# A change to a kernel

A Trainium2 kernel in raw Bass. Each change is traced through the code before it is run; then its result is given, and at the end why.

## The inputs

From the reference program:

~~~python
D_MODEL = 1024
BATCH = 1
SEQ = 256
DEPTH = 1
HEAD_DIM = 64
N_HEADS_A = D_MODEL // (2 * HEAD_DIM)
N_HEADS_B = D_MODEL // (2 * HEAD_DIM)
WIDTH_A = N_HEADS_A * HEAD_DIM
WIDTH_B = N_HEADS_B * HEAD_DIM
MIX_WIDTH = WIDTH_A + WIDTH_B
N_IDX_HEADS = 8
IDX_DIM = 64
TOPK_MAX = 256
D_FF = 2816
N_BUCKETS = 32
MAX_DISTANCE = 128
SPARSE_BLOCK = 32
SB_BLOCK = 128
N_SUBLAYERS = 3
N_MOD = 3 * N_SUBLAYERS
EPS = 1e-6
IN_SIZES = [WIDTH_A, WIDTH_A, WIDTH_A, N_IDX_HEADS * IDX_DIM, IDX_DIM, N_IDX_HEADS,
            WIDTH_B, WIDTH_B, WIDTH_B]
IN_COLS = sum(IN_SIZES)
IN_SPLITS = list(np.cumsum(IN_SIZES)[:-1])
FOURIER_GROUPS = 4
FOURIER_WIDTH = D_MODEL // 2
FOURIER_GROUP_DIM = FOURIER_WIDTH // FOURIER_GROUPS
MLA_HEADS = 8
QK_NOPE_DIM = 64
QK_ROPE_DIM = 32
V_HEAD_DIM = (D_MODEL // 2) // MLA_HEADS
Q_LORA_RANK = 384
KV_LORA_RANK = 256
Q_BLOCK = 128
ROPE_THETA = 10000.0
NORM_EPS = 1e-6
N_ADA = 9
SPLIT_1 = FOURIER_WIDTH
SPLIT_2 = SPLIT_1 + Q_LORA_RANK
def setup_inputs(seed=0):
    out = dict(first_inputs(seed))
    for name, value in second_inputs(seed + 1).items():
        if name != "x":
            out[name + "_2"] = value
    return out
def setup_inputs(seed=0):
    import zlib
    import numpy as np
    out = dict(_drawn_inputs(seed))
    spreads = {}
    factors = {'g_out_a': 5.218,
     'g_out_b': 5.179,
     'ada_b_2': 4.914,
     'ffn1_norm_2': 8.0,
     'mix_norm_2': 8.0,
     'q_norm_2': 8.0,
     'w_q_up_2': 8.0,
     'kv_norm_2': 8.0,
     'w_kv_up_2': 3.713,
     'w_mla_out_2': 3.765,
     'ffn2_norm_2': 55.033,
     'final_norm_2': 8.753}
    for name, (base, spread) in spreads.items():
        noise = np.random.default_rng([zlib.crc32(name.encode()), seed]).standard_normal(out[name].shape)
        drawn = base * np.exp(spread * noise) if base else spread * noise
        out[name] = __import__('jax').numpy.asarray(drawn.astype(out[name].dtype))
    for name, factor in factors.items():
        out[name] = (out[name] * factor).astype(out[name].dtype)
    return out
~~~

## The kernel

This version passes the check below. Parts that the changes do not touch are left out, as marked.

~~~python
from contextlib import ExitStack
import concourse.bass as bass
from concourse import mybir
F32 = mybir.dt.float32
F32R = mybir.dt.float32r
I32 = mybir.dt.int32
ALU = mybir.AluOpType
ACT = mybir.ActivationFunctionType
AX = mybir.AxisListType
P = 128
D = 1024
S = 256
T = S // P
KD = D // P
F = 2816
FC = 256
NC = F // FC
NB = 512
PIECE = 2048
# ... lines 20 to 35 left out
QL, KVL = 384, 256
def program(nc, a, out):
    ctx = ExitStack()
    with ctx:
# ... lines 40 to 43 left out
        x_res = sb("x_res", [P, T, D])
        y_row = sb("y_row", [P, T, D])
        nT = sb("nT", [P, KD, S])
# ... lines 47 to 55 left out
        gate = sb("gate", [P, 2, D])
# ... lines 57 to 65 left out
        stat = sb("stat", [P, 64])
# ... lines 67 to 73 left out
        ps = ctx.enter_context(nc.psum_tensor("ps", [P, 8, NB], F32))
# ... lines 75 to 103 left out
        wi = stat[:, 32:48]
# ... lines 105 to 109 left out
        bias = nT
# ... lines 111 to 161 left out
        h_done = sem("h_done")
# ... lines 163 to 167 left out
        down_done = sem("down_done")
        fsq_done = sem("fsq_done")
        dve_step = sem("dve_step")
# ... lines 171 to 198 left out
        A0 = {"F0": 0, "M1": NC, "F1": NC + 8, "F2": 2 * NC + 8, "M2": 3 * NC + 8, "F3": 4 * NC + 8}
        B0 = {"F0": 0, "M1": NC, "F1": NC + 9, "F2": 2 * NC + 9, "M2": 3 * NC + 9, "F3": 3 * NC + 21}
        D0 = {"F0": 0, "M1": NC, "F1": NC + 2, "F2": 2 * NC + 2, "M2": 3 * NC + 2, "F3": 3 * NC + 4}
        FFN = ["F0", "F1", "F2", "F3"]
        ffn_w = {
            "F0": (a["w_ffn_gate"][0, 0], a["w_ffn_up"][0, 0], a["w_ffn_down"][0, 0]),
            "F1": (a["w_ffn_gate"][0, 1], a["w_ffn_up"][0, 1], a["w_ffn_down"][0, 1]),
# ... lines 206 to 208 left out
        NORM = {"F0": 0, "M1": 1, "F1": 2, "F2": 3, "M2": 4, "F3": 5, "end": 6}
        w1, w2 = a["w_ada"][0], a["ada_w_2"][0]
        ada_steps = {
            "F0": [(w1, 2 * D, 3 * D, 0, 0), (w1, 6 * D, 2 * D, 0, D)],
            "F1": [(w1, 8 * D, D, 0, 0), (w2, 0, 2 * D, 1, 0)],
# ... lines 214 to 217 left out
        col_sums = {
# ... lines 219 to 221 left out
            "F1 late": [(ADA, 1, 0, 3), (ADA + D, 1, 1, 3)],
# ... lines 223 to 228 left out
        gates = {
            "F0": [(0, b1[2 * D:3 * D], 0, a["g_post"][0, 0], 0.5), (3 * D, b1[5 * D:6 * D], 1, a["g_post"][0, 1], 1.0)],
            "F1": [(0, b1[8 * D:9 * D], 0, a["g_post"][0, 2], 0.5)],
# ... lines 232 to 234 left out
        n_gates = {"F0": 0, "F1": 2, "F2": 3, "F3": 5}
        n_buf = {"F0": (0, 0), "F1": (1, 1), "F2": (2, 1), "F3": (3, 2)}
        n_ada = {"F0": 4, "F1": 14, "F2": 22, "F3": 32}
# ... lines 238 to 249 left out
        for stage, after in (("F0", "M1"), ("M1", "F1"), ("F1", "F2"), ("F2", "M2"), ("M2", "F3"), ("F3", "end")):
            if stage == "M1":
                RMS += ["index keys", "M1 out b", "M1 out a"]
            if stage == "M2":
                RMS += ["q latent", "kv latent"]
            if stage in ("F0", "M1", "F1"):
                RMS += [f"post {stage} {t}" for t in range(T)]
            RMS += [f"{after} {t}" for t in range(T)]
        TR = {"F0": 0, "M1": 1, "O1": 2, "F1": 3, "F2": 4, "M2": 5, "O2": 6, "F3": 7}
# ... lines 259 to 269 left out
        def down_piece(f, c):
            if isinstance(c, int) and c == NC - 1:
                return SLOT_A, A0[f] + NC - 1
# ... lines 273 to 278 left out
        def piece1(half, g):
            if half:
                return SLOT_B, B0["M1"] + g
            return (SLOT_D, D0["M1"]) if g == 0 else (SLOT_A, A0["M1"] + g - (1 if g < KI else 0))
        ki_piece = SLOT_A, A0["M1"] + KI - 1
        out1 = {(1, 0): (SLOT_B, B0["M1"] + 7), (1, 1): (SLOT_D, D0["M1"] + 1),
                (0, 0): (SLOT_A, A0["M1"] + 7), (0, 1): (SLOT_B, B0["M1"] + 8)}
# ... lines 286 to 288 left out
        def output_at(stage, t):
            return (4, 2)[t] if stage[0] == "M" else 4 + 2 * t
        def x_junk(half):
            return sil[:].rearrange("p t n -> p (t n)") if half == 0 else gate[:, 0, 0:NB]
        prob4 = prob.rearrange("p a (b n) -> p (a b) n", n=NB)
        def rms_ready(e, name):
            e.wait_ge(rms_done, RMS.index(name) + 1)
        def output_ready(e, stage, t):
            if stage[0] == "F" and t == 0:
                e.wait_ge(down_done, FFN.index(stage) + 1)
            elif stage[0] == "F":
                used(e, down_piece(stage, NC - 1))
            elif t == 0:
                e.wait_ge(mix_half, 1 if stage == "M1" else 2)
            else:
                e.wait_ge(w_used[SLOT_B], B0["F1" if stage == "M1" else "F3"])
        block = ctx.enter_context(nc.Block())
        @block.sync
        def _(sp):
# ... lines 308 to 313 left out
            def load(s, use, parts):
                raw_free(s, use)
                for dst, src in parts:
                    sp.dma_start(dst, src).then_inc(raw_loaded[s], 16)
            def load_k4(s, use, src, k0, c0, n, nk=4):
                dst = slot(w_raw, s, nk * n).rearrange("p (k n) -> p k n", n=n)
                m = nk // 2
                load(s, use, [(dst[:, 0:m], src[:, k0:k0 + m, c0:c0 + n]),
                              (dst[:, m:nk], src[:, k0 + m:k0 + nk, c0:c0 + n])])
            def load_gu(f, half, c):
# ... lines 324 to 327 left out
                for g, w in enumerate((wg, wu)):
                    src = w.rearrange("(k p) n -> p k n", p=P)[:, 4 * half:4 * half + 4, bass.ds(c * FC, FC)]
                    sp.dma_start(dst[:, :, g, :], src).then_inc(raw_loaded[s], 16)
            def load_down(f, c):
                s, use = down_piece(f, c)
                src = ffn_w[f][2].rearrange("(c p) n -> p c n", p=P)
                dst = w_raw[:, s, :].rearrange("p (k n) -> p k n", n=D)
                raw_free(s, use)
                for j in range(2):
                    sp.dma_start(dst[:, j], src[:, bass.ds(c * 2 + j, 1), :].rearrange("p a n -> p (a n)")
                                 if not isinstance(c, int) else src[:, c * 2 + j, :]).then_inc(raw_loaded[s], 16)
            def load_ada(f, half, j):
# ... lines 340 to 342 left out
                src = w.rearrange("(p j) n -> p j n", j=KD)
                wait(sp, ada_done[half], j + n_ada[f])
                settle(j)
                sp.dma_start(ada_raw[:, half, 0:n], src[:, bass.ds(j, 1), c0:c0 + n].rearrange("p a n -> p (a n)")
                             if not isinstance(j, int) else src[:, j, c0:c0 + n]).then_inc(ada_loaded[half], 16)
# ... lines 348 to 356 left out
            def ffn_loads(f, next_a, next_b):
                load_gu(f, 0, 1)
                load_gu(f, 1, 1)
                wait(sp, h_done, 2 * NORM[f])
# ... lines 361 to 369 left out
                load_down(f, NC - 3)
                for i, (_, b, buf, post, _) in enumerate(gates[f]):
                    sp.dma_start(gate[:, buf, :], b.rearrange("(a n) -> a n", a=1).broadcast_to([P, D]))\
                        .then_inc(gate_loaded[buf], 16)
                    if post is not None:
                        sp.dma_start(post_gain[:, i, :], post.rearrange("(a n) -> a n", a=1).broadcast_to([P, D]))\
# ... lines 376 to 378 left out
                load_gu(f, 0, NC - 1)
                load_gu(f, 1, NC - 1)
                load_down(f, NC - 2)
                load_ada_rest(f, 2)
                load_ada_rest(f, 3)
                load_down(f, NC - 1)
# ... lines 385 to 390 left out
            src = w1.rearrange("(p j) n -> p j n", j=KD)
            def load_first(j):
# ... lines 393 to 395 left out
                sp.dma_start(first_raw[:, j % 3, :].rearrange("p (j n) -> p j n", n=D), src[:, row:row + 2, m * D:(m + 1) * D])\
# ... lines 397 to 399 left out
            for t in range(T):
                sp.dma_start(x_res[:, t, :], a["x"][0, t * P:(t + 1) * P, :]).then_inc(x_loaded, 16)
# ... lines 402 to 410 left out
            def load2(name):
# ... lines 412 to 416 left out
                elif what == "q_up":
                    dst = slot(w_raw, s, 3 * QL).rearrange("p (k n) -> p k n", n=QL)
                    src = a["w_q_up_2"][0].rearrange("(k p) n -> p k n", p=P)[:, :, h * QL:(h + 1) * QL]
                    load(s, use, [(dst[:, 0:2], src[:, 0:2]), (dst[:, 2:3], src[:, 2:3])])
# ... lines 421 to 430 left out
            for i in range(1, len(GROUPS1)):
# ... lines 432 to 436 left out
                if i == KI:
                    sp.wait_ge(n_lo, 4 * (TR["M1"] + 1))
# ... lines 439 to 445 left out
            load_gu("F1", 0, 0)
            load_gu("F1", 1, 0)
            ffn_loads("F1", lambda: load_gu("F2", 0, 0), lambda: load_gu("F2", 1, 0))
            ffn_loads("F2", lambda: load2("q 0"), lambda: load2("q 1"))
            sp.wait_ge(h_done, 2 * NORM["M2"])
# ... lines 451 to 465 left out
            for t in range(T):
                sp.wait_ge(y_ready, 12 + t + 1)
                sp.dma_start(out[0, t * P:(t + 1) * P, :], y_row[:, t, :]).then_inc(out_stored, 16)
            sp.wait_ge(out_stored, 16 * T)
        @block.gpsimd
        def _(pool):
# ... lines 472 to 479 left out
            def zero_acc(f):
                wait(pool, h_done, 2 * NORM[f])
                if f == "F0":
                    pool.wait_ge(toe_stored, 16)
                elif f == "F2":
                    pool.wait_ge(gate_out, 6)
                    pool.wait_ge(cols_out, COLS.index("F1 late") + 1)
                for half, (_, _, n, _, at) in enumerate(ada_steps[f]):
                    pool.memset(mod_acc[:, half, 0:at + n], 0.0).then_inc(acc_zero, 1)
            def rms(name, dst, ss, s, v):
                pool.wait_ge(s, v)
                pool.tensor_scalar(ss, ss, EPS, None, ALU.add).then_inc(pool_step, 1)
# ... lines 492 to 494 left out
            def norm_rms(f):
                for t in range(T):
                    rms(f"{f} {t}", stat[:, 8 + t:9 + t], stat[:, t:t + 1], sq_done, 2 * NORM[f] + 1 + t)
            def post_rms(f):
                for t in range(T):
                    rms(f"post {f} {t}", stat[:, 10 + t:11 + t], stat[:, 2 + t:3 + t], fsq_done,
                        2 * {"F0": 0, "M1": 1, "F1": 2}[f] + 1 + t)
# ... lines 502 to 505 left out
            norm_rms("M1")
            rms("index keys", stat[:, 14:16], stat[:, 12:14], ki_sq, 1)
# ... lines 508 to 522 left out
            rms("M1 out b", stat[:, 12:14], stat[:, 4:6], osq_done, 2)
            pool.wait_ge(sel_ready, 1)
            causal(diag(work), 2, OFF).then_inc(mask_ready, 1)
            rms("M1 out a", stat[:, 14:16], stat[:, 6:8], osq_done, 4)
            post_rms("M1")
            norm_rms("F1")
            zero_acc("F1")
            post_rms("F1")
# ... lines 531 to 533 left out
            rms("q latent", stat[:, 48:50], stat[:, 4:6], lat_sq, 4)
            rms("kv latent", stat[:, 50:52], stat[:, 6:8], lat_sq, 4)
# ... lines 536 to 540 left out
        def _(act):
# ... lines 542 to 550 left out
            def norm_squares(f):
                r = NORM[f]
                for t in range(T):
                    if r:
                        act.wait_ge(h_done, 2 * r - 1 + t)
                    else:
                        act.wait_ge(x_loaded, 16 * T)
                    act.activation(y_row[:, t, :], x_res[:, t, :], ACT.Square, scale=D ** -0.5, accum_out=stat[:, t:t + 1]).then_inc(sq_done, 1)
            def norm_hi(r):
                for j in range(KD // 2):
                    act.wait_ge(n_ready, 8 * r + 2 * j + 2)
                    copy(nT_hi[:, 2 * j:2 * j + 2, :], nT[:, 2 * j:2 * j + 2, :]).then_inc(n_hi, 1)
            def body(f, c, down=True, gu=True, nxt=PIECE):
                i = FFN.index(f) * NC
                if down and gu:
                    split_hi(*down_piece(f, c - 1))
                    act.wait_ge(h_ready, c + i)
                    copy(hT_hi[:], h_act[:]).then_inc(ht_hi, 1)
                elif down:
                    act.wait_ge(h_ready, c + i)
                    copy(nT_hi[:, 0:2, :], h_act[:]).then_inc(ht_hi, 1)
                    if nxt:
                        split_hi(SLOT_D, D0[f] + NC, nxt)
                if gu:
                    if isinstance(c, int) and c == NC - 1:
                        split_hi(*down_piece(f, c))
                    else:
                        split_hi(*gate_up(f, 0, c + 1))
                    used(act, gate_up(f, 1, c))
                    wait(act, h_ready, c + i)
                    b = 2 if isinstance(c, int) and c == 0 else 0
                    act.activation(sil[:], ps[:, b, :].rearrange("p (k n) -> p k n", n=S), ACT.Silu).then_inc(silu_done, 1)
                    if nxt:
                        split_hi(*gate_up(f, 1, c + 1), nxt)
            def ffn(f, nxt=PIECE):
                if f in ("F1", "F3"):
                    split_hi(*gate_up(f, 1, 0))
                norm(f)
                body(f, 0, down=False)
                body(f, 1)
                with act.Fori(2, NC - 1) as c:
                    body(f, c)
                body(f, NC - 1, nxt=nxt)
                body(f, NC, gu=False, nxt=nxt)
            def residual_sq(stage):
# ... lines 596 to 602 stand in the diff
            for blk, rows in enumerate((
                [("b_ada", 72), ("g_pre", 24), ("g_out_a", 4), ("g_out_b", 4)],
                [("ada_b_2", 72), ("ffn1_norm_2", 8), ("mix_norm_2", 8), ("ffn2_norm_2", 8), ("q_norm_2", 3), ("kv_norm_2", 2)],
            )):
                at = 0
                for name, n in rows:
                    v = a[name]
                    v = v.rearrange("a b n -> (a b n)") if len(v.shape) == 3 else v.rearrange("a n -> (a n)")
                    act.dma_start(vec_rows[at:at + n, blk, :], v.rearrange("(r q) -> r q", q=P)).then_inc(small_loaded, 16)
                    at += n
            act.dma_start(gki[:], a["g_kidx"].broadcast_to([P, DH])).then_inc(small_loaded, 16)
            act.dma_start(freq[:], a["inv_freq"].broadcast_to([P, 16])).then_inc(small_loaded, 16)
            act.dma_start(pos_i[:], a["positions_2"].rearrange("a (t p) -> p (a t)", p=P), allow_slow_non_contiguous=True)\
                .then_inc(small_loaded, 16)
            for h in range(H):
# ... lines 618 to 624 left out
            norm("M1")
# ... lines 626 to 634 left out
            def out_squares(half, i):
                for t in range(T):
                    wait(act, osq_done, 2 * i + t - 1)
                    act.activation(x_junk(t), y_row[:, t, half * NB:(half + 1) * NB], ACT.Square, scale=NB ** -0.5,
                                   accum_out=stat[:, 4 + 2 * i + t:5 + 2 * i + t]).then_inc(osq_done, 1)
# ... lines 640 to 678 left out
            for h in range(H):
                for t in range(T):
                    act.wait_ge(lmax_ready, h + 1)
                    cols = slice(0, S) if t else slice(S, CAUSAL)
                    act.activation(z_sb[:, h, cols], z_sb[:, h, cols], ACT.Exp,
                                   bias=stat[:, 16 + 2 * h + t:17 + 2 * h + t],
# ... lines 685 to 697 left out
            for j in range(2):
                act.wait_ge(n_ready, 8 * TR["O1"] + 2 * j + 6)
                copy(nT_hi[:, 2 * j:2 * j + 2, :], nT[:, 2 * j:2 * j + 2, :]).then_inc(n_hi, 1)
            split_hi(*gate_up("F1", 0, 0))
            residual_sq("M1")
            ffn("F1")
            residual_sq("F1")
            ffn("F2", nxt=4 * QL)
# ... lines 706 to 727 left out
            for t in range(T):
                wait(act, lat_sq, 2 * t)
                act.activation(x_junk(0)[:, 0:QL], lat[:, t, 0:QL], ACT.Square, scale=QL ** -0.5,
                               accum_out=stat[:, 4 + t:5 + t]).then_inc(lat_sq, 1)
                act.activation(x_junk(1)[:, 0:KVL], lat[:, t, QL:QL + KVL], ACT.Square, scale=KVL ** -0.5,
                               accum_out=stat[:, 6 + t:7 + t]).then_inc(lat_sq, 1)
# ... lines 734 to 748 left out
            copy(x_hi[:, 0:3, :], nT[:, 0:3, :]).then_inc(lat_hi, 1)
# ... lines 750 to 758 left out
            copy(x_hi[:, 4:8, :], nT[:, 4:8, :]).then_inc(f_hi, 1)
# ... lines 760 to 767 left out
            for h in range(H):
# ... lines 769 to 771 left out
                for t in range(T):
                    act.activation(prob4[:, h % 4, t * S:(t + 1) * S], ps[:, 4 + h % 3, t * S:(t + 1) * S], ACT.Exp,
                                   bias=stat[:, 16 + 2 * h + t:17 + 2 * h + t],
# ... lines 775 to 779 left out
            copy(x_hi[:, 0:4, :], nT[:, 0:4, :]).then_inc(omT_hi, 1)
# ... lines 781 to 784 left out
            for j in range(KD // 2):
                act.wait_ge(n_ready, 8 * TR["O2"] + 2 * j + 2)
                copy(nT_hi[:, 2 * j:2 * j + 2, :], nT[:, 2 * j:2 * j + 2, :]).then_inc(n_hi, 1)
# ... lines 788 to 793 left out
            ffn("F3", nxt=0)
            for t in range(T):
                act.wait_ge(h_done, 11 + t)
                act.activation(y_row[:, t, :], x_res[:, t, :], ACT.Square, scale=D ** -0.5, accum_out=stat[:, t:t + 1]).then_inc(sq_done, 1)
        @block.vector
        def _(dve):
            steps = [0]
            def link(ins):
                steps[0] += 1
                ins.then_inc(dve_step, 1)
                dve.wait_ge(dve_step, steps[0])
# ... lines 805 to 808 left out
            def norm(f):
# ... lines 810 to 812 left out
                batch = {"F0": "start", "M1": "F0 late", "F2": "F1 late", "M2": "F2 late"}.get(f)
# ... lines 814 to 816 left out
                norm_out(TR[f], lambda k, src: (dve.tensor_scalar(nT[:, k, :], src, cols[:, 0, k:k + 1], cols[:, 1, k:k + 1],
                                                              ALU.mult, ALU.add)))
            def norm_rows(f):
                for t in range(T):
                    rms_ready(dve, f"{f} {t}")
                    dve.tensor_scalar(y_row[:, t, :], x_res[:, t, :], stat[:, 8 + t:9 + t], None, ALU.mult).then_inc(y_ready, 1)
            def norm_out(r, scaled):
                def lo(j):
                    dve.wait_ge(n_hi, 4 * r + j + 1)
                    dve.tensor_tensor(nT_lo[:, 2 * j:2 * j + 2, :], nT[:, 2 * j:2 * j + 2, :],
# ... lines 827 to 834 left out
            def mods_out(batch):
                dve.wait_ge(acc_cols, COLS.index(batch) + 1)
                for i, (_, blk, m, r) in enumerate(col_sums[batch]):
                    src = ps[:, cols_bank(batch), KD * i:KD * i + KD]
                    b = vec_col[:, blk, KD * m:KD * m + KD]
                    if m % 3 == 0:
                        last = dve.tensor_tensor(mod_col[:, r, 1, :], src, b, ALU.add)
                        link(last)
                    else:
                        g = gain_at.get(r, (0, 72))
                        link(dve.tensor_tensor(mod_col[:, r, 0, :], src, b, ALU.add))
                        link(dve.scalar_tensor_tensor(mod_col[:, r, 0, :], mod_col[:, r, 0, :], 1.0,
                                                      vec_col[:, g[0], g[1]:g[1] + KD], ALU.add, ALU.mult))
                dve.sem_inc(cols_out, 1)
            def gate_half(f, i, half):
                _, _, buf, post, factor = gates[f][i]
                n = 2 * (n_gates[f] + i) + half
                v = gate[:, buf, half * NB:(half + 1) * NB]
                dve.wait_ge(gate_loaded[buf], 16 * (n_buf[f][buf] + 1))
                dve.wait_ge(acc_gate, n + 1)
                link(dve.tensor_tensor(v, ps[:, 2 + half, :], v, ALU.add))
                if post is None:
                    dve.tensor_scalar(v, v, factor, None, ALU.mult).then_inc(gate_out, 1)
                else:
                    dve.wait_ge(post_loaded[i], 16 * {"F0": 1, "F1": 2}[f])
                    dve.scalar_tensor_tensor(v, v, factor, post_gain[:, i, half * NB:(half + 1) * NB],
                                             ALU.mult, ALU.mult).then_inc(gate_out, 1)
            def ada(f, half, j):
# ... lines 863 to 869 left out
                dve.scalar_tensor_tensor(acc, ada_raw[:, half, 0:n], cj, acc, ALU.mult, ALU.add).then_inc(ada_done[half], 1)
            def rest(f, step):
                if f not in ada_rest:
                    return
                blk, half = ada_rest[f][2], step % 2
                acc = mod_acc[:, 1, 0:D]
                dve.wait_ge(ada_loaded[half], 16 * (n_ada[f] - 3 + KD + step // 2))
                if step:
                    dve.wait_ge(ada_done[1 - half], n_ada[f] + KD + (step + 1) // 2)
                link(dve.scalar_tensor_tensor(acc, ada_raw[:, half, 0:D], c_act[:, blk, 2 * step:2 * step + 1], acc,
                                              ALU.mult, ALU.add))
                dve.scalar_tensor_tensor(acc, ada_raw[:, half, D:2 * D], c_act[:, blk, 2 * step + 1:2 * step + 2], acc,
                                         ALU.mult, ALU.add).then_inc(ada_done[half], 1)
            def body(f, c, down=True, gu=True, nxt=PIECE, mods=False, hooks=((), (), ())):
                i = FFN.index(f) * NC
                if down and gu:
                    split_lo(*down_piece(f, c - 1))
                    dve.wait_ge(ht_hi, c + i)
                    dve.tensor_tensor(hT_lo[:], h_act[:], hT_hi[:].bitcast(F32), ALU.subtract).then_inc(ht_lo, 1)
                    for hook in hooks[0]:
                        hook()
                    if mods:
                        ada(f, 0, c - 1)
                    for hook in hooks[1]:
                        hook()
                    if mods:
                        ada(f, 1, c - 1)
                elif down:
                    dve.wait_ge(ht_hi, c + i)
                    dve.tensor_tensor(nT_lo[:, 0:2, :], h_act[:], nT_hi[:, 0:2, :].bitcast(F32), ALU.subtract).then_inc(ht_lo, 1)
                    if nxt:
                        split_lo(SLOT_D, D0[f] + NC, nxt)
                if gu:
                    if isinstance(c, int) and c == NC - 1:
                        split_lo(*down_piece(f, c))
                    else:
                        split_lo(*gate_up(f, 0, c + 1))
                    dve.wait_ge(silu_done, c + i + 1)
                    wait(dve, ht_lo, c + i)
                    b = 3 if isinstance(c, int) and c == 0 else 1
                    dve.tensor_tensor(h_act[:], ps[:, b, :].rearrange("p (k n) -> p k n", n=S), sil[:], ALU.mult)\
                        .then_inc(h_ready, 1)
                    if nxt:
                        split_lo(*gate_up(f, 1, c + 1), nxt)
                for hook in hooks[2]:
                    hook()
            def ffn(f, nxt=PIECE):
                norm(f)
                if f != "F2":
                    split_lo(*gate_up(f, 1, 0))
                body(f, 0, down=False)
                dve.wait_ge(acc_zero, 1 + {"F0": 2, "F1": 4, "F2": 6, "F3": 7}[f])
                with dve.Fori(1, KD + 1) as c:
                    body(f, c, mods=True)
                body(f, NC - 2, hooks=([lambda: rest(f, 0)],
                                       [lambda: mods_out(f"{f} early")] if f"{f} early" in COLS else (),
                                       [lambda: rest(f, 1), lambda: gate_half(f, 0, 0)]))
                body(f, NC - 1, nxt=nxt, hooks=([lambda: rest(f, 2)], [lambda: gate_half(f, 0, 1)], [lambda: rest(f, 3)]))
                body(f, NC, gu=False, nxt=nxt)
            def residual(stage, buf, post):
# ... lines 930 to 943 stand in the diff
                    dve.tensor_copy(vec_col[:, b, 0:VECS[b]], ps[:, 7, b * P:b * P + VECS[b]]).then_inc(vec_ready, 1)
            dve.wait_ge(rel_loaded, 32)
            dve.tensor_copy(rel_bc[0:BUCKETS], rel_in[0:BUCKETS, :].rearrange("p (h o) -> p h o", o=1)
                            .broadcast_to([BUCKETS, H, P])).then_inc(rel_ready, 1)
            dve.wait_ge(c_ready, 1)
            dve.wait_ge(acc_zero, 1)
            for j in range(KD):
                dve.wait_ge(first_loaded[j % 3], 16 * (j // 3 + 1))
                if j:
                    dve.wait_ge(ada_done[(j - 1) % 2], (j - 1) // 2 + 1)
                m, row = j // 4, 2 * (j % 4)
                acc = first_acc[:, m * D:(m + 1) * D]
                link(dve.scalar_tensor_tensor(acc, first_raw[:, j % 3, 0:D], c_act[:, 0, row:row + 1], acc, ALU.mult, ALU.add))
                dve.scalar_tensor_tensor(acc, first_raw[:, j % 3, D:2 * D], c_act[:, 0, row + 1:row + 2], acc,
                                         ALU.mult, ALU.add).then_inc(ada_done[j % 2], 1)
                if j == 4:
# ... lines 960 to 964 left out
            norm("M1")
            gate_half("F0", 1, 0)
            gate_half("F0", 1, 1)
# ... lines 968 to 975 left out
            for t in range(T):
                link(dve.tensor_copy(kw_row[:, t, :], ps[:, 4 + t, 0:72]))
                link(dve.tensor_scalar(wi[:, t * H:(t + 1) * H], kw_row[:, t, 64:72], (H * DH) ** -0.5, None, ALU.mult))
            link(dve.scalar_tensor_tensor(ki2[:, :, 0:DH], kw_row[:, :, 0:DH], 1.0 / DH, kw_row[:, :, 0:DH], ALU.mult, ALU.mult))
            dve.tensor_reduce(stat[:, 12:14], ki2[:, :, 0:DH], AX.X, ALU.add).then_inc(ki_sq, 1)
            rms_ready(dve, "index keys")
            for t in range(T):
                for half in range(2):
                    link(dve.scalar_tensor_tensor(ki2[:, t, half * DH:(half + 1) * DH], kw_row[:, t, 0:DH], stat[:, 14 + t:15 + t],
# ... lines 985 to 990 left out
            dve.scalar_tensor_tensor(u_sb[:], z_sb[:], 0.0, e_sb[:], ALU.max, ALU.add).then_inc(u_ready, 1)
            split_lo(*piece1(0, 4))
            for h in range(H):
                dve.wait_ge(idx_relu, h + 1)
                for t in (1, 0):
# ... lines 996 to 999 left out
                    else:
                        dve.wait_ge(idx_acc, 2 * h)
                        dve.scalar_tensor_tensor(score[:, cols], relu[:, h % 4, cols], w, score[:, cols],
                                                 ALU.mult, ALU.add).then_inc(idx_acc, 1)
            def topk(first, last):
                for r in range(first, last):
                    for t in (1, 0):
                        cols = slice(0, S) if t else slice(S, CAUSAL)
                        src = score if r == 0 else work
                        dve.max(stat[:, 48 + 8 * t:56 + 8 * t], src[:, cols]).then_inc(top_found, 1)
                    for t in (1, 0):
                        cols = slice(0, S) if t else slice(S, CAUSAL)
                        src = score if r == 0 else work
                        dve.wait_ge(top_found, 2 * r + 2 - t)
                        dve.match_replace(out=work[:, cols], in_to_replace=stat[:, 48 + 8 * t:56 + 8 * t],
                                          in_values=src[:, cols], imm_value=DONE).then_inc(top_taken, 1)
# ... lines 1016 to 1029 stand in the diff
                dve.wait_ge(ob_mm, 1)
                dve.tensor_copy(y_row[:, t, NB:2 * NB], ps[:, 4 + t, :]).then_inc(ob_out, 1)
            topk(5, TOPK // 8)
            dve.tensor_scalar(work[:], work[:], DONE, OFF, ALU.not_equal, ALU.mult).then_inc(sel_ready, 1)
            rms_ready(dve, "M1 out b")
            for t in range(T):
                v = y_row[:, t, NB:2 * NB]
                link(dve.tensor_scalar(v, v, stat[:, 12 + t:13 + t], None, ALU.mult))
            dve.sem_inc(ob_ready, 1)
            dve.wait_ge(bias_loaded, 16 * H)
            dve.wait_ge(mask_ready, 1)
            dve.wait_ge(r_mm, H)
            for cols, src in ((slice(0, S), bias[:, :, :]), (slice(S, CAUSAL), bias[:, :, P:S])):
                w = work[:, cols]
                n = w.shape[1]
                link(dve.tensor_tensor(u_sb[:, :, cols], src, w.rearrange("p (o n) -> p o n", o=1).broadcast_to([P, H, n]), ALU.add))
# ... lines 1046 to 1060 left out
            for h in range(H):
                dve.wait_ge(l_mm, h + 1)
                link(dve.scalar_tensor_tensor(z_sb[:, h, :], ps[:, 4 + h % 4, 0:CAUSAL], DH ** -0.5, u_sb[:, h, :],
                                              ALU.mult, ALU.add))
                dve.sem_inc(l_out, 1)
                for t in range(T):
                    cols = slice(0, S) if t else slice(S, CAUSAL)
                    m = stat[:, 16 + 2 * h + t:17 + 2 * h + t]
                    link(dve.tensor_reduce(m, z_sb[:, h, cols], AX.X, ALU.max, negate=True))
# ... lines 1070 to 1072 left out
            link(dve.reciprocal(trig[:, 1, :, 0:H], trig[:, 0, :, 0:H]))
# ... lines 1074 to 1076 left out
            for t in range(T):
                rs = trig[:, 1, t, 0:H].rearrange("p (h o) -> p h o", o=1).broadcast_to([P, H, DH])
                dve.tensor_tensor(y_row[:, t, 0:NB].rearrange("p (h d) -> p h d", d=DH),
                                  ps[:, t, :].rearrange("p (h d) -> p h d", d=DH), rs, ALU.mult).then_inc(oa_out, 1)
            rms_ready(dve, "M1 out a")
            for t in range(T):
                v = y_row[:, t, 0:NB]
                link(dve.tensor_scalar(v, v, stat[:, 14 + t:15 + t], None, ALU.mult))
            dve.sem_inc(o_ready, 1)
            out_half(6, 0, 2, nT)
            out_lo(0, 2, nT)
            split_lo(*out1[0, 1])
            split_lo(*gate_up("F1", 0, 0))
            residual("M1", 1, True)
            ffn("F1")
            residual("F1", 0, True)
            ffn("F2", nxt=4 * QL)
            residual("F2", 0, False)
            norm("M2")
            gate_half("F2", 1, 0)
            gate_half("F2", 1, 1)
# ... lines 1098 to 1101 left out
            link(dve.tensor_copy(pos_f[:], pos_i[:]))
            for t in range(T):
                link(dve.tensor_scalar(angle[:, t, :], freq[:], pos_f[:, t:t + 1], None, ALU.mult))
            link(dve.tensor_scalar(trig[:, 3], angle[:], 0.15915494309189535, ROUND, ALU.mult, ALU.add))
            link(dve.tensor_scalar(trig[:, 3], trig[:, 3], ROUND, None, ALU.subtract))
            for part in TWO_PI:
                link(dve.scalar_tensor_tensor(angle[:], trig[:, 3], -part, angle[:], ALU.mult, ALU.add))
# ... lines 1109 to 1111 left out
            rms_ready(dve, "kv latent")
            for t in range(T):
                dve.tensor_scalar(lat[:, t, 0:QL], lat[:, t, 0:QL], stat[:, 48 + t:49 + t], None, ALU.mult).then_inc(lat_ready, 1)
                dve.tensor_scalar(lat[:, t, QL:QL + KVL], lat[:, t, QL:QL + KVL], stat[:, 50 + t:51 + t], None, ALU.mult)\
# ... lines 1116 to 1119 left out
            link(dve.tensor_tensor(trig[:, 4], trig[:, 2], trig[:, 2], ALU.mult))
            link(dve.tensor_scalar(trig[:, 4], trig[:, 4], -2.0, 1.0, ALU.mult, ALU.add))
            dve.wait_ge(lat_tr, 1)
            for k in (3, 4, 0, 1, 2):
                src = ps[:, (6, 6, 7, 7, 5)[k], (k % 2) * S:(k % 2 + 1) * S]
                dst = nT[:, k, :] if k < 3 else h_act[:, k - 3, :]
                dve.tensor_scalar(dst, src, vec_col[:, 1, 96 + k:97 + k], None, ALU.mult).then_inc(lat_out, 1)
# ... lines 1127 to 1131 left out
            def rotate(x1, x2, o1, o2, tmp, co, si):
                link(dve.tensor_tensor(tmp[:, 0], x1, co, ALU.mult))
                link(dve.tensor_tensor(tmp[:, 1], x2, si, ALU.mult))
                link(dve.tensor_tensor(tmp[:, 2], x2, co, ALU.mult))
                link(dve.tensor_tensor(tmp[:, 3], x1, si, ALU.mult))
                link(dve.tensor_tensor(o1, tmp[:, 0], tmp[:, 1], ALU.subtract))
                link(dve.tensor_tensor(o2, tmp[:, 2], tmp[:, 3], ALU.add))
# ... lines 1139 to 1145 left out
            for t in range(T):
                kr = k_row[:, t, :].rearrange("p (h d) -> p h d", d=QH)
                for o, src in ((QK, k_rot), (QK + 16, k_rot2)):
                    link(dve.tensor_copy(kr[:, :, o:o + 16], src[:, t, :].rearrange("p (o r) -> p o r", o=1).broadcast_to([P, H, 16])))
            lo2("q_up 0")
            dve.wait_ge(lat_hi, 2)
            dve.tensor_tensor(x_lo[:, 0:3, :], nT[:, 0:3, :], x_hi[:, 0:3, :].bitcast(F32), ALU.subtract).then_inc(lat_lo, 1)
            dve.wait_ge(up_out, 4)
            for t in range(T):
                kr = k_row[:, t, :].rearrange("p (h d) -> p h d", d=QH)
                link(dve.tensor_copy(kr[:, :, 0:QK], kv_row[:, t, :].rearrange("p (h d) -> p h d", d=P)[:, :, 0:QK]))
# ... lines 1157 to 1174 left out
            for g in range(4):
                dve.tensor_copy(nT[:, 4 + g, :], ps[:, 4 + g // 2, (g % 2) * S:(g % 2 + 1) * S]).then_inc(f_out, 1)
            lo2("g2 1")
            dve.wait_ge(f_hi, 1)
            dve.tensor_tensor(x_lo[:, 4:8, :], nT[:, 4:8, :], x_hi[:, 4:8, :].bitcast(F32), ALU.subtract).then_inc(f_lo, 1)
            lo2("g3 0")
            lo2("fourier 0")
            def softmax_max(h):
                dve.wait_ge(s_mm, h + 1)
                m = stat[:, 16 + 2 * h:18 + 2 * h]
# ... lines 1185 to 1200 left out
            link(dve.reciprocal(trig[:, 2, :, 0:H], trig[:, 0, :, 0:H]))
            dve.wait_ge(om_mm, H)
            for t in range(T):
                rs = trig[:, 2, t, 0:H].rearrange("p (h o) -> p h o", o=1).broadcast_to([P, H, DH])
                dve.tensor_tensor(y_row[:, t, 0:NB].rearrange("p (h d) -> p h d", d=DH),
# ... lines 1206 to 1211 left out
            def gate_yb(n):
# ... lines 1213 to 1215 left out
                v = y_row[:, :, n * NB:(n + 1) * NB]
                b = 2 - 2 * n
                link(dve.tensor_tensor(v, ps[:, b:b + 2, :], sig[:, :, D + n * NB:D + (n + 1) * NB], ALU.mult))
                dve.tensor_tensor(v, v, sig[:, :, n * NB:(n + 1) * NB], ALU.add).then_inc(yb_out, 1)
# ... lines 1220 to 1222 left out
            for k in range(4):
                dve.tensor_copy(nT[:, k, :], ps[:, 6 + k // 2, (k % 2) * S:(k % 2 + 1) * S]).then_inc(omT_out, 1)
            dve.wait_ge(omT_hi, 1)
            dve.tensor_tensor(x_lo[:, 0:4, :], nT[:, 0:4, :], x_hi[:, 0:4, :].bitcast(F32), ALU.subtract).then_inc(omT_lo, 1)
# ... lines 1227 to 1229 left out
            def y_out(j):
                dve.wait_ge(n_tr, 4 * TR["O2"] + j + 1)
                for i in range(2):
                    dve.tensor_copy(nT[:, 2 * j + i, :], ps[:, 6 + j % 2, i * S:(i + 1) * S]).then_inc(n_ready, 1)
            def y_lo(j):
                dve.wait_ge(n_hi, 4 * TR["O2"] + j + 1)
                k = slice(2 * j, 2 * j + 2)
                dve.tensor_tensor(nT_lo[:, k, :], nT[:, k, :], nT_hi[:, k, :].bitcast(F32), ALU.subtract).then_inc(n_lo, 1)
# ... lines 1238 to 1253 left out
            ffn("F3", nxt=0)
            residual("F3", 0, False)
            dve.wait_ge(post_loaded[0], 48)
            for t in range(T):
                rms_ready(dve, f"end {t}")
                dve.scalar_tensor_tensor(y_row[:, t, :], x_res[:, t, :], stat[:, 8 + t:9 + t], post_gain[:, 0, :],
                                         ALU.mult, ALU.mult).then_inc(y_ready, 1)
        @block.tensor
        def _(pe):
# ... lines 1263 to 1268 left out
            def norm_transposes(ready):
                for j in range(KD // 2):
                    for k in (2 * j, 2 * j + 1):
                        for t in range(T):
                            if j == 0 and k == 0:
                                ready(t)
                            last = pe.transpose(ps[:, 4 + j, (k % 2) * S + t * P:(k % 2) * S + (t + 1) * P],
                                                y_row[:, t, k * P:(k + 1) * P], ident[:])
# ... lines 1277 to 1305 left out
            def body(f, c, down=True, gu=True, first_norm=None, first=False, hooks=((), (), ())):
                i = FFN.index(f) * NC
                first_chunk = isinstance(c, int) and c == 0
                bank = 2 if first_chunk else 0
                def gate_up_half(half):
                    s, use = gate_up(f, half, c)
                    weights(s, use)
                    col_group(s, half, bank, first_norm).then_inc(w_used[s], 1)
                if gu:
                    if not (isinstance(c, int) and c <= 1):
                        pe.wait_ge(h_ready, c + i)
                    gate_up_half(0)
                for hook in hooks[0]:
                    hook()
                if gu:
                    gate_up_half(1)
                for hook in hooks[1]:
                    hook()
                if down:
                    s, use = down_piece(f, c - 1)
                    weights(s, use)
                    pe.wait_ge(ht_lo, c + i)
                    last_chunk = not gu
                    xh, xl = (nT_hi, nT_lo) if last_chunk else (hT_hi, hT_lo)
                    for t in range(T):
                        for j in range(2):
                            for n in range(2):
                                last = mm3(ps[:, 4 + 2 * t + n, :], xh[:, j, t * P:(t + 1) * P], xl[:, j, t * P:(t + 1) * P],
                                           w_hi[:, s, j * D + n * NB:j * D + (n + 1) * NB],
                                           w_lo[:, s, j * D + n * NB:j * D + (n + 1) * NB],
                                           start=(first and j == 0), stop=(last_chunk and j == 1))
                        if last_chunk and t == 0:
                            last.then_inc(down_done, 1)
                    last.then_inc(w_used[s], 1)
                for hook in hooks[2]:
                    hook()
            def sum_columns(batch, acc):
                n, f, bank = COLS.index(batch), batch.split()[0], cols_bank(batch)
                if n:
# ... lines 1345 to 1347 left out
                    if bank == 0:
                        pe.wait_ge(h_ready, (FFN.index(f) + 1) * NC)
# ... lines 1350 to 1372 left out
            def ffn(f):
# ... lines 1374 to 1376 left out
                body(f, 0, down=False, first_norm=TR[f])
                body(f, 1, first=True)
                with pe.Fori(2, NC - 2) as c:
                    body(f, c)
                body(f, NC - 2, hooks=([lambda: sum_columns(f"{f} early", acc_flat)] if f"{f} early" in COLS else (),
                                       [lambda: sum_gate(f, 0, 0)], ()))
                body(f, NC - 1, hooks=([lambda: sum_gate(f, 0, 1)], (), ()))
                body(f, NC, gu=False)
# ... lines 1385 to 1404 left out
            norm("M1")
# ... lines 1406 to 1418 left out
            group_half(0, 0, TR["M1"])
            group_half(0, 1, TR["M1"])
            pe.wait_ge(gate_out, 2 * n_gates["F1"])
# ... lines 1422 to 1485 left out
            def out_transposes(half, bank):
                for j in range(2):
                    for i in range(2):
                        for t in range(T):
                            last = pe.transpose(ps[:, bank + j, i * S + t * P:i * S + (t + 1) * P],
                                                y_row[:, t, half * NB + (2 * j + i) * P:half * NB + (2 * j + i + 1) * P], ident[:])
# ... lines 1492 to 1524 left out
            banks = [[ps[:, output_at("M1", t) + n, :] for t in range(T)] for n in range(2)]
# ... lines 1526 to 1541 left out
            ffn("F1")
# ... lines 1543 to 1602 left out
            for i in range(8):
                src = k_row if i < 4 else q_row
# ... lines 1605 to 1608 left out
                for j in range(2):
                    h = 2 * (i % 4) + j
                    for t in range(T):
                        last = pe.transpose(ps[0:QH, 4 + i % 4, j * S + t * P:j * S + (t + 1) * P],
                                            src[:, t, h * QH:(h + 1) * QH], ident[:])
# ... lines 1614 to 1659 left out
            for k in range(4):
                for t in range(T):
                    last = pe.transpose(ps[:, 6 + k // 2, (k % 2) * S + t * P:(k % 2) * S + (t + 1) * P],
                                        y_row[:, t, k * P:(k + 1) * P], ident[:])
# ... lines 1664 to 1671 left out
            def y_transposes(half):
                pe.wait_ge(yb_out, half + 1)
                for j in range(2):
                    for i in range(2):
# ... lines 1676 to 1678 left out
                        for t in range(T):
                            last = pe.transpose(ps[:, 6 + j, i * S + t * P:i * S + (t + 1) * P],
                                                y_row[:, t, k * P:(k + 1) * P], ident[:])
# ... lines 1682 to 1741 left out
~~~

## The check

Each version is built for the chip and then run in the instruction-level simulator with its race detector on. The run must end, and the outputs must be finite and agree with the reference within bounds. A version can fail by a data race, a semaphore race, a deadlock, NaN or inf, wrong values, a read of memory that it has not written, or a refusal by the build. The simulator fills memory that was never written with NaN and refuses most reads of bytes that still belong to an earlier tile. The race detector takes semaphore waits and drains, with what follows from them, as order. Queue order serves between TensorE's matmuls and transposes, except in the row-tile case below; on another engine it does not order a compute instruction's write after an earlier compute instruction's read, whatever the distance. It also counts as data races, when nothing orders them, two engines on one PSUM bank and 32-partition quadrant, reads included; two matmuls from different row tiles of one tiling mode into one bank and quadrant; and two Pool instructions in which different Q7 cores both read or both write the same 16 partitions, the cores being counted from each operand's start partition. A wait on an engine's compute instruction covers its earlier compute instructions. Most reads of SBUF or PSUM bytes last written under another tensor's name are refused, padding included.

## Change 1, to the kernel above

~~~diff
--- before.py
+++ after.py
@@ -596,7 +596,8 @@
                 for t in range(T):
                     output_ready(act, stage, t)
                     b = output_at(stage, t)
-                    act.activation(y_row[:, t, :], ps[:, b:b + 2, :].rearrange("p b n -> p (b n)"),
+                    junk = nT[:, 4 * t:4 * t + 4, :].rearrange("p k n -> p (k n)")
+                    act.activation(junk, ps[:, b:b + 2, :].rearrange("p b n -> p (b n)"),
                                    ACT.Square, scale=D ** -0.5, accum_out=stat[:, 2 + t:3 + t]).then_inc(fsq_done, 1)
             act.wait_ge(c_loaded, 32)
             act.activation(c_act[:], c_in[:], ACT.Silu).then_inc(c_ready, 1)
@@ -930,14 +931,14 @@
                 for t in range(T):
                     b = output_at(stage, t)
                     src = ps[:, b:b + 2, :].rearrange("p b n -> p (b n)")
+                    output_ready(dve, stage, t)
+                    link(dve.tensor_tensor(y_row[:, t, :], src, gate[:, buf, :], ALU.mult))
                     if post:
                         rms_ready(dve, f"post {stage} {t}")
-                        link(dve.scalar_tensor_tensor(y_row[:, t, :], src, stat[:, 10 + t:11 + t], gate[:, buf, :],
-                                                      ALU.mult, ALU.mult))
+                        dve.scalar_tensor_tensor(x_res[:, t, :], y_row[:, t, :], stat[:, 10 + t:11 + t], x_res[:, t, :],
+                                                 ALU.mult, ALU.add).then_inc(h_done, 1)
                     else:
-                        output_ready(dve, stage, t)
-                        link(dve.tensor_tensor(y_row[:, t, :], src, gate[:, buf, :], ALU.mult))
-                    dve.tensor_tensor(x_res[:, t, :], x_res[:, t, :], y_row[:, t, :], ALU.add).then_inc(h_done, 1)
+                        dve.tensor_tensor(x_res[:, t, :], x_res[:, t, :], y_row[:, t, :], ALU.add).then_inc(h_done, 1)
             def vectors():
                 dve.wait_ge(vec_tr, 1)
                 for b in range(2):
@@ -1016,14 +1017,14 @@
                     dve.wait_ge(top_taken, 2 * r + 2)
             split_lo(*piece1(1, 4))
             dve.wait_ge(score_causal, 1)
-            topk(0, 2)
+            topk(0, 1)
             for h in range(H):
                 dve.wait_ge(r_mm, h + 1)
                 dve.tensor_tensor(z_sb[:, h, :], z_sb[:, h, :], ps[:, 4 + h % 4, 0:CAUSAL], ALU.subtract).then_inc(r_out, 1)
             dve.wait_ge(r_out, H)
             dve.tensor_scalar(z_sb[:], z_sb[:], 0.0, None, ALU.min).then_inc(loga_ready, 1)
             split_lo(*piece1(0, 5))
-            topk(2, 5)
+            topk(1, 5)
             split_lo(*piece1(1, 5))
             split_lo(*piece1(0, 6))
             for t in range(T):
~~~

### Trace

1. The diff, hunk by hunk.
   - `residual_sq` (act): the discarded elementwise output moves from `y_row[:, t, :]` to `nT[:, 4t:4t+4, :]`, flattened to 1024 columns. It still reads `ps[:, b:b+2, :]`, still accumulates into `stat[:, 2+t]`, and still increments `fsq_done`.
   - `residual` (dve): `output_ready` and the product of `ps[:, b:b+2]` with `gate[:, buf, :]` into `y_row` now come before `rms_ready`, for every stage. With `post`, the second instruction becomes `x_res = y_row * stat[:, 10+t] + x_res`, incrementing `h_done`. Without `post`, the old pair stays.
   - `topk`: the split 0..2, 2..5 becomes 0..1, 1..5.

2. Shapes and operands of hunk 1. `nT` is `[P, KD, S]` = [128, 8, 256]. For t = 0 the slice is k 0..3, which is 4*256 = 1024 elements; for t = 1 it is k 4..7, again 1024. The input is two banks of 512 fp32, so 1024 as well. ScalarE reads PSUM and writes SBUF, which is legal. The output is only junk, so its values matter to nobody provided `nT` is dead.

3. Is `nT` dead when the junk is written? For F0 and F1 the printed readers of `nT` are `norm_hi` (act) and the lo subtraction in `norm_out` (dve), whose products feed the gate and up matmuls.
   - `output_ready` at t = 0 waits `down_done` to reach `FFN.index(stage) + 1`. That increment comes from the last chunk's down matmuls on PE, which wait `ht_lo`, a DVE increment issued after the norm's subtractions. A wait on an engine's compute instruction covers its earlier compute instructions, so those reads are ordered.
   - For M1, `bias = nT` is read by DVE's tensor_tensor into `u_sb`, long before `out_half(6, 0, 2, nT)` refills k 0..3. `out_lo(0, 2, nT)` reads those again, and ACT copies them to `nT_hi`. The mixing matmuls that need the lo parts are in omitted lines, as is the increment of `mix_half`; the printed lines show nothing against the order. At t = 1 ACT writes k 4..7 after `w_used[SLOT_B]`.
   - The next write of `nT` by DVE is in `norm_out` of the next stage, after `n_tr`, which depends on `y_row` scaled with a statistic that ACT computes after its junk instruction. Pool's rms wait on `sq_done` covers ACT's earlier instructions. This closes on the printed part.

4. `y_row` under the new order. Before, ACT put junk there and DVE overwrote it after `rms_ready`. Now only DVE writes it in `residual`. Does anyone still read an older `y_row`? The stage's norm transposes on PE precede its matmuls, and `output_ready` waits on those matmuls, so for F stages it closes. For M1 the transposes by `out_transposes` feed the matmuls before the output. The next ACT write is in `norm_squares`, after `h_done` of 2r-1+t. At t = 0 that covers DVE's read of row 0, because the new `h_done` increment rides on the instruction that reads `y_row[:, t, :]`. Closes.

5. `gate` reads now happen earlier. In F0, half 1 of gate 0 is written in body NC-1's hooks[1], before that body's h_act multiply, whose `h_ready` leads ACT to `ht_hi`, on which DVE waits in body NC. DVE's own earlier write is therefore covered before `residual`. M1 uses buffer 1, written by `gate_half("F0", 1, ...)` after `norm("M1")`, with many `link` waits in between. Closes.

6. The arithmetic: (src * gate) * r + x equals x + (src * r) * gate up to rounding. `link` on the first instruction waits on `dve_step`, so the second reads a landed `y_row`. `stat[:, 10+t]` is waited by `rms_ready`. In-place `x_res` has identical input and output patterns. One PSUM input, one SBUF input in the first; legal for VectorE.

7. Now the PSUM banks. In `residual`, the lines are `output_ready(dve, stage, t)` and then `tensor_tensor(y_row[:, t, :], src, ...)` with `src = ps[:, b:b+2, :]`. In `residual_sq`, `output_ready(act, stage, t)` and then the activation reading `ps[:, b:b+2, :]`. Does anything order the two readers? Take F0, t = 0: `output_at` gives 4, so banks 4 and 5 on all 128 partitions. Both engines wait `down_done` >= 1, and both are released by the same increment. ACT's increment `fsq_done` is seen only by Pool (`post_rms`, value 2*0+1+0 = 1), and Pool's increment reaches DVE through `rms_ready`. In the new code that wait stands after DVE's PSUM read. ACT waits on nothing from DVE before its read.

8. The old code: `rms_ready(dve, "post F0 0")` came first, so chain ACT read, `fsq_done`, Pool, `rms_done`, DVE read kept the two engines apart on the bank. The moved line removed that chain for the PSUM read. For t = 1, banks 6 and 7: DVE's read follows `rms_ready` for t = 0, which covers ACT's first activation only, so ACT's second read of banks 6 and 7 is again unordered with DVE's. M1 has the same at banks 4,5 and 2,3, and F1 repeats F0. F2 and F3 pass no `post` and have no printed `residual_sq` call.

9. Is read against read a fault? The Trainium skill's PSUM page states that two engines on one bank and quadrant at once raise `PSUM_COLLISION`, ScalarE read with VectorE read included. The check counts it too, reads included. Nothing orders these, so the detector reports it.

10. `topk`: round 0 reads `score`, later rounds `work`, and each round ends with `wait_ge(top_taken, 2 * r + 2)`. Rounds 0, then 1..4, then 5 on: every round still runs once, and counts 2r+2 carry on unchanged. Only placement among the `r_mm` subtractions moves: DVE reads bank 4 + h % 4 one round earlier, still behind `r_mm`. Closes.

11. Weighing: the hang, value and memory questions close on the printed lines. The unordered pair of reads in banks 4 and 5 after F0 holds on every schedule and is met first, at the first post-normed residual. The forecast is a data race in the form of a PSUM bank conflict between ACT and DVE.

Verdict before the run: it fails with a data race (chance of passing: 4 in 100).

### Result

The version failed with a data race.

~~~text
PsumBankConflict: PSUM bank conflict (core 0): Activation READ(ps) and the earlier DVE READ(ps) both use PSUM bank 4, partitions 0-31, and nothing orders them: the earlier instruction is DVE instruction #125 and engine Activation is only synchronized with DVE instructions through #123.
Prior Instruction I-1802 : DVE TensorTensor wait:S[down_done]>=1 out=[dt.float32@y_row_set:[[2048, 128], [1, 1024]]] in=[dt.float32@ps_set+2048:[[4096, 128], [1, 1024]], dt.float32@gate_set:[[2048, 128], [1, 1024]]] op=AluOpType.mult  update:S[dve_step]++1
Current Instruction I-923 : ACT Activation wait:S[down_done]>=1 out=[dt.float32@nT_set:[[2048, 128], [1, 1024]], dt.float32@stat_set+2:[[64, 128], [1, 1]]] in=[dt.float32@ps_set+2048:[[4096, 128], [1, 1024]], 0, 0.03125, 0] func=ActivationFunctionType.Square  update:S[fsq_done]++1
~~~

## Trying a fix

Steps 7 and 8 found it: I-1802 is DVE's gate product and I-923 ACT's square, both reading bank 4 after `down_done`>=1. DVE #125 lies beyond ACT's known #123. DVE must wait on `fsq_done` before every post-normed product, in F0, M1 and F1.

~~~diff
--- before.py
+++ after.py
@@ -933,4 +933,6 @@
                     src = ps[:, b:b + 2, :].rearrange("p b n -> p (b n)")
                     output_ready(dve, stage, t)
+                    if post:
+                        dve.wait_ge(fsq_done, 2 * {"F0": 0, "M1": 1, "F1": 2}[stage] + 1 + t)
                     link(dve.tensor_tensor(y_row[:, t, :], src, gate[:, buf, :], ALU.mult))
                     if post:
~~~

The waits are 1 and 2 for F0, 3 and 4 for M1, 5 and 6 for F1, the counts Pool already uses. ACT reads each bank pair first and waits on nothing of DVE's product, so no cycle arises, and the product still precedes `rms_ready`. A hidden reader of `nT` in left-out lines, or a fault of the moved `topk` round, remains the main risk; the printed order speaks against both. Chance of passing: 90 in 100.

The patched version passed the check.

The run confirms the order the added `fsq_done` waits supply; the patched version was not run on a chip. The patch cures the fault: DVE's product follows ACT's read of the same banks in all three post-normed stages, and still precedes `rms_ready`. It gives up only the overlap of those two reads. The kept `output_ready(dve, stage, t)` is redundant with `post`, since ACT waits for the same before its read. The `nT` and `topk` hunks passed only together with the rest.

## Why change 1 failed

The deciding rule, in the check and on the Trainium skill's PSUM page, is that two engines on one bank and quadrant with nothing to order them conflict, reads included. Before the change, `rms_ready` stood ahead of DVE's PSUM read in `residual`, and Pool's statistic behind it followed ACT's read, so that wait kept the two engines apart.

A chip would be at risk too: the page measures ScalarE-read against VectorE-read as `PSUM_COLLISION` with mostly wrong data. This kernel was not run on a chip.

The trace in hindsight. The forecast was right, and steps 7 and 8 decided it.

Step 7 is too wide in "ACT waits on nothing from DVE before its read": ACT's last body waits `act.wait_ge(h_ready, c + i)`, a DVE increment, and the message has ACT synchronized with DVE through #123. What is missing is an order, either way, between ACT's read and #125.

The F0 calls of `residual_sq` and `residual` are in left-out lines; the message bears them out. Step 3's M1 part rests on left-out lines, as it says. The failing run does not settle the conflicts of step 8 at t = 1, M1 and F1; the patched version's `fsq_done` wait covers all three stages.

To carry over. When a PSUM read or write is moved ahead of a wait, check whether that wait, perhaps through a third engine, was what kept another engine's access to the same bank and quadrant apart; a shared wait on the producing matmul orders neither reader against the other.
